# A change to a kernel

A Trainium2 kernel in raw Bass. Each change is traced through the code before it is run; then its result is given, and at the end why.

## The inputs

From the reference program:

~~~python
D_MODEL = 2048
BATCH = 1
SEQ = 256
DEPTH = 2
MEM_LEN = 256
N_EVEN = (DEPTH + 1) // 2
N_ODD = DEPTH // 2
WIDTH_A = D_MODEL // 2
WIDTH_B = D_MODEL // 2
POOL_WINDOWS = (2, 4, 8, 16)
N_POOL_GROUPS = len(POOL_WINDOWS)
POOL_GROUP = WIDTH_A // N_POOL_GROUPS
HGRN_HEAD_DIM = 128
HGRN_HEADS = WIDTH_B // HGRN_HEAD_DIM
HGRN_CHUNK = 32
SB_HEAD_DIM = 128
SB_HEADS = D_MODEL // SB_HEAD_DIM
SB_BLOCK = 128
XA_HEADS = 4
XA_HEAD_DIM = D_MODEL // XA_HEADS
EVEN_IN = 2 * WIDTH_A + 4 * WIDTH_B
ODD_IN = 4 * D_MODEL
EPS = 1e-6
kernel_name = 'hybrid_pool_hgrn2_stickbreak_block'
_drawn_inputs = setup_inputs
def setup_inputs(seed: int = 0) -> dict:
    key = jax.random.key(seed)
    ks = jax.random.split(key, 20)
    f32 = jnp.float32
    nrm = lambda k, shape, s: jax.random.normal(k, shape, f32) * s
    return {
        'x': nrm(ks[0], (BATCH, SEQ, D_MODEL), 1.0),
        'mem': nrm(ks[1], (BATCH, MEM_LEN, D_MODEL), 1.0),
        'norm_mix_g': 1.0 + nrm(ks[2], (DEPTH, D_MODEL), 0.02),
        'norm_xa_g': 1.0 + nrm(ks[3], (DEPTH, D_MODEL), 0.02),
        'norm_mem_g': 1.0 + nrm(ks[4], (DEPTH, D_MODEL), 0.02),
        'final_norm_g': 1.0 + nrm(ks[5], (D_MODEL,), 0.02),
        'w_in_even': nrm(ks[6], (N_EVEN, D_MODEL, EVEN_IN), D_MODEL ** -0.5),
        'pool_w': nrm(ks[7], (N_EVEN, N_POOL_GROUPS, POOL_GROUP, POOL_GROUP), POOL_GROUP ** -0.5),
        'pool_scale': 1.0 + nrm(ks[8], (N_EVEN, WIDTH_A), 0.02),
        'hgrn_lower_bounds': nrm(ks[9], (N_EVEN + 1, WIDTH_B), 0.1),
        'hgrn_norm_g': 1.0 + nrm(ks[10], (N_EVEN, WIDTH_B), 0.02),
        'w_out_even': nrm(ks[11], (N_EVEN, WIDTH_A + WIDTH_B, D_MODEL), (WIDTH_A + WIDTH_B) ** -0.5),
        'w_in_odd': nrm(ks[12], (N_ODD, D_MODEL, ODD_IN), D_MODEL ** -0.5),
        'w_out_odd': nrm(ks[13], (N_ODD, D_MODEL, D_MODEL), D_MODEL ** -0.5),
        'xa_wq': nrm(ks[14], (DEPTH, D_MODEL, D_MODEL), D_MODEL ** -0.5),
        'xa_wkv': nrm(ks[15], (DEPTH, D_MODEL, 2 * D_MODEL), D_MODEL ** -0.5),
        'xa_wo': nrm(ks[16], (DEPTH, D_MODEL, D_MODEL), D_MODEL ** -0.5),
    }
def setup_inputs(seed=0):
    import zlib
    import numpy as np
    out = dict(_drawn_inputs(seed))
    spreads = {}
    factors = {'norm_xa_g': 8.0,
     'norm_mem_g': 8.0,
     'final_norm_g': 2.742,
     'pool_scale': 8.0,
     'hgrn_norm_g': 7.436}
    for name, (base, spread) in spreads.items():
        noise = np.random.default_rng([zlib.crc32(name.encode()), seed]).standard_normal(out[name].shape)
        drawn = base * np.exp(spread * noise) if base else spread * noise
        out[name] = __import__('jax').numpy.asarray(drawn.astype(out[name].dtype))
    for name, factor in factors.items():
        out[name] = (out[name] * factor).astype(out[name].dtype)
    return out
~~~

## The kernel

This version passes the check below. Parts that the changes do not touch are left out, as marked.

~~~python
from contextlib import ExitStack
import concourse.bass as bass
from concourse import mybir
ALU = mybir.AluOpType
ACT = mybir.ActivationFunctionType
AX = mybir.AxisListType
F32 = mybir.dt.float32
F32R = mybir.dt.float32r
P = 128
D = 2048
S = 256
KT = D // P
CH = 256
NP = 4
KP = KT // NP
EPS = 1e-6
HC = 32
NHC = S // HC
HEAD = 128
XA_HEADS = 4
# ... lines 21 to 37 left out
C_KV0, C_POOL, C_GATE, C_HGRN, C_OUT0, C_XQ0, C_OX0 = 0, 16, 20, 24, 40, 48, 56
C_KV1, C_SB, C_OUT1, C_XQ1, C_OX1, C_END = 64, 80, 112, 120, 128, 136
def build(nc, x, mem, params, consts, inv_count, final_gain, pool_w, w_in_even, w_out_even, w_in_odd, w_out_odd,
          xa_wq, xa_wkv, xa_wo, out, stop=None):
    with ExitStack() as ctx:
# ... lines 43 to 49 left out
        ypair = sb("ypair", [P, KT, 2, S], F32R)
        xT = sb("xT", [P, KT, S])
        xkT = sb("xkT", [P, KT, S])
# ... lines 53 to 58 left out
        tmp = sb("tmp", [P, 2, 2, S])
        mrs = sb("mrs", [P, S + 2])
# ... lines 61 to 63 left out
        xq_qp = xq_v.rearrange("p m h n -> p (m h n)").rearrange("p (k h n) -> p k h n", k=4, h=2)
        SCR = 8192
        scratch = sb("scratch", [P, SCR])
        ps = ctx.enter_context(nc.psum_tensor("ps", [P, 8, 512], F32))
# ... lines 68 to 73 left out
        def view(off, *shape):
# ... lines 75 to 78 left out
            v = scratch[:, off:off + n]
            if len(shape) == 2:
                v = v.rearrange("p (a b) -> p a b", a=shape[0])
            if len(shape) == 3:
# ... lines 83 to 88 stand in the diff
        rs_col2 = rs_col.unsqueeze(2).to_broadcast([P, 2, S])
        mrs_row2 = mrs[:, 0:S].unsqueeze(1).to_broadcast([P, 2, S])
        eps = small[:, 10:11]
        xa_negmax, xa_sum, xa_rsum = small[:, 4:6], small[:, 6:8], small[:, 8:10]
        lb, oml = small[:, 16:24], small[:, 24:32]
        lb_t0, lb_t1 = small[:, 32:40], small[:, 40:48]
        in_sq = scratch[:, 0:NP * KP * S].rearrange("p (q n) -> p q n", q=NP)
# ... lines 96 to 98 left out
        hg_ke, hg_eb, hg_kt = view(2048, 2, S), view(2560, 2, S), view(3072, 2, S)
        hg_q, hg_ken, hg_i = view(3584, 2, S), view(4096, 4, P), view(4608, 2, S)
        hg_sc, hg_o, hg_sq = view(4096, 4, P), view(5120, 2, S), view(5632, 4, P)
# ... lines 102 to 107 stand in the diff
        xq_q, xq_e = view(0, 4, S), view(1024, 2, S)
        sb_q, sb_k, sb_v, sb_sg = view(0, 2, S), view(512, 2, S), view(1024, 2, S), view(1536, 2, S)
        sb_l, sb_sp, sb_a = view(2048, 2, 3 * P), view(2816, 2, 3 * P), view(3584, 2, 3 * P)
        sb_rc, sb_at = view(4352, 2, 3 * P), view(5120, 2, 3 * P)
        par_in, const_in, x_in, pool_in, out_done = (sem(n) for n in ("par_in", "const_in", "x_in", "pool_in", "out_done"))
        mem_in = [sem(f"mem_in{p}") for p in range(NP)]
        raw_in = [sem(f"raw_in{p}") for p in range(NP)]
        head_mem = [sem(f"head_mem{g}") for g in range(len(GROUPS))]
        head_w = [[sem(f"head_w{g}{j}") for j in range(2)] for g in range(len(GROUPS))]
        hi_ready = sem("hi_ready")
        lo_ready = sem("lo_ready")
        piece_done = sem("piece_done")
# ... lines 120 to 127 stand in the diff
            xa_q xa_qhi xa_qlo xa_khi xa_klo xa_vhi xa_vlo xa_ptlo xa_scores xa_max xa_exp xa_rs xa_p xa_ptr xa_pt xa_pv xa_hi
            sb_qr sb_kr sb_z sb_abs sb_exp sb_ln sb_sp0 sb_sp1 sb_cum sb_log sb_tr sb_at sb_aexp sb_am sb_vr sb_av sb_gate sb_gsig sb_gg sb_y
            cs_zero row_done fin_gain fin_sq fin_part fin_mean fin_root fin_rs""".split()
        s = {n: sem(n) for n in names}
        fin_out = [[sem(f"fin_out{half}{r}") for r in range(2)] for half in range(2)]
        def head_slot(g, j):
            a, b = GROUPS[g]
            w = (2 * (a // KP) + j) % NP
# ... lines 136 to 144 left out
        W_q, W_kv, W_o = ([wview(w[l]) for l in range(2)] for w in (xa_wq, xa_wkv, xa_wo))
        @block.sync
        def _(sp):
            def load_chunk(c, w, col):
                for p in range(NP):
                    sp.wait_ge(lo_ready, c * 4 + (p + 1))
                    sp.dma_start(raw[:, p], w[:, KP * p:KP * (p + 1), bass.ds(col, CH)]).then_inc(raw_in[p], 16)
            def plain(c0, w, n_chunks, first=0):
# ... lines 153 to 166 stand in the diff
                sp.wait_ge(lo_ready, c * 4 + (p + 1))
                sp.dma_start(raw[:, p], w[:, KP * p:KP * (p + 1), col:col + CH]).then_inc(raw_in[p], 16)
            for g, (a, b) in enumerate(GROUPS):
                if g >= 3:
                    sp.dma_start(xkT[:, a:b, :], mem[:, a:b, :]).then_inc(head_mem[g], 16)
                for j in range(2):
                    if a >= 2 * KP:
# ... lines 174 to 188 stand in the diff
            plain(C_POOL, W_ine, 8)
            with sp.Fori(0, 4, 1) as it:
                for j, base in enumerate((3, 4, 2, 5)):
                    load_chunk(it * 4 + (C_HGRN + j), W_ine, it * CH + base * WIDTH)
            plain(C_OUT0, W_oute, 8)
            plain(C_XQ0, W_q[0], 8)
            plain(C_OX0, W_o[0], 8)
# ... lines 196 to 203 stand in the diff
            plain(C_OUT1, W_outo, 8)
            plain(C_XQ1, W_q[1], 8)
            sp.wait_ge(s["sb_tr"], 16)
            sp.dma_start(fin_gain, final_gain).then_inc(s["fin_gain"], 16)
            wide(C_OX1, W_o[1], 0)
            for r in range(2):
                for half in (1, 0):
                    cols = slice(half * D // 2, (half + 1) * D // 2)
                    sp.wait_ge(fin_out[half][r], 2)
                    sp.dma_start(out[0, r * P:(r + 1) * P, cols], xv[:, r, cols]).then_inc(out_done, 16)
            sp.wait_ge(out_done, 64)
        @block.tensor
        def _(pe):
            mm, tr = nc.tensor.matmul, nc.tensor.transpose
            def piece(c, parity, p, operand, mode, ready=None, evacuated=1):
                if p == 0:
                    pe.wait_ge(evac_done, c + evacuated)
                pe.wait_ge(lo_ready, c * 4 + (p + 5))
                if ready is not None:
                    pe.wait_ge(ready[0], ready[1] + 2 * (p + 1))
# ... lines 224 to 231 left out
                last.then_inc(piece_done, 1)
            def chunk(c, parity, operand, mode, ready=None, hooks=(), evacuated=1):
                for p in range(NP):
                    piece(c, parity, p, operand, mode, ready, evacuated)
                    for at, work in hooks:
                        if at == p:
                            work()
            def stats(n, columns=False):
                pe.wait_ge(s["acc_ready"], n)
                if n > 1:
                    pe.wait_ge(s["rs_raw"], n - 1)
                bank = ps[:, 7, :]
                last = mm(bank[:, 0:S], ones, acc[:, 0, :], start=True, stop=not columns, skip_group_check=True)
                for r in range(2 if columns else 0):
# ... lines 246 to 263 stand in the diff
                        for r in range(2):
                            last = mm(ps[:, 2 * (e % 2) + r, :].rearrange("p (b n) -> p b n", b=2),
                                      ypair[:, k, x_part, r * P:(r + 1) * P],
                                      wpair[:, KP * p + 2 * a:KP * p + 2 * a + 2, w_part, :],
                                      start=(k == 0 and x_part == w_part), stop=(k == KT - 1 and x_part == 1))
                last.then_inc(piece_done, 1)
# ... lines 270 to 284 left out
            def last_stage(c0, ready):
                hooks = attend_hooks(XA_HEADS, XA_HEADS - 1, at=0)
# ... lines 287 to 313 left out
            def out_stage(c0, ready, heads=None, hooks=()):
                if heads is not None:
                    hooks = attend_hooks(heads, XA_HEADS - 1, at=0)
# ... lines 317 to 329 left out
            def attend_hooks(base, h, at):
                n = h + (base + 1)
                def scores():
                    pe.wait_ge(s["xa_klo"], n)
                    pe.wait_ge(ypair_ready, h * 2 + (40 if base else 16))
                    for half in range(2):
                        pe.wait_ge(s["xa_qlo"], n * 2 + (half - 1))
# ... lines 337 to 344 stand in the diff
                def turn():
                    pe.wait_ge(s["xa_p"], n)
                    for m in range(2):
# ... lines 348 to 370 left out
            pe.wait_ge(s["zero_ready"], 1)
            for n in range(10):
                mm(ps[:, 7, 0:P], sq[:, 0, 0:P], sq[:, 0, 0:P], start=True, stop=True, skip_group_check=True)
            for g, (a, b) in enumerate(GROUPS):
                for j in range(2):
                    w, kk = head_slot(g, j)
                    if head_ends(g):
                        pe.wait_ge(ypair_ready, 2 * (a // KP + 1))
                        pe.wait_ge(lo_ready, 2 * (a // KP) + j + 5)
                    else:
                        pe.wait_ge(s["mem_lo"], head_parts(g, 0) // 2 + 1)
                        pe.wait_ge(s["lo_part"], head_parts(g, j))
                    for k in range(a, b):
                        for t in range(2):
                            mm(ps[:, 2 * j + t, :], wpair[:, KP * w + k % KP, 0, t * P:(t + 1) * P],
                               ypair[:, k].rearrange("p h n -> p (h n)"), start=(k == 0), stop=False)
                        for t in range(2):
                            last = mm(ps[:, 2 * j + t, S:2 * S], wpair[:, KP * w + k % KP, 1, t * P:(t + 1) * P],
                                      ypair[:, k, 0], start=False, stop=(k == KT - 1))
                    if head_ends(g):
                        last.then_inc(piece_done, 1)
            chunk(2, 0, ypair, "T", hooks=((1, lambda: (
# ... lines 393 to 399 stand in the diff
                else:
                    chunk(c, c % 2, xpair, "T")
            def pool_product(g):
                def work():
                    pe.wait_ge(pool_in, 32)
                    pe.wait_ge(s["mixed_ready"], g + 1)
                    if g >= 2:
                        pe.wait_ge(s["pool_y"], 2 * (g - 1))
                    for b in range(2):
                        for t in range(2):
                            last = mm(ps[:, 4 + g % 2, b * S:(b + 1) * S], pool_wt[:, g, t, b * P:(b + 1) * P],
                                      pool_u[:, 2 * g + t, :], start=(t == 0), stop=(t == 1), skip_group_check=True)
                    last.then_inc(s["pool_mm"], 1)
# ... lines 413 to 445 left out
            def hgrn_tail(it, at, turn_at):
                def outputs():
# ... lines 448 to 453 left out
                    for h in range(2):
                        for n in range(1, NHC):
                            a, band = 2 * h + n // 4, (n % 4) * HC
# ... lines 457 to 466 left out
            hgrn(0, False)
            with pe.Fori(1, 4, 1) as it:
                hgrn(it, True)
# ... lines 470 to 478 stand in the diff
                    for h in range(2):
                        mm(ps[:, 4 + h, 0:P], sb_q[:, h, 0:P], sb_k[:, h, 0:P],
                           start=True, stop=False, skip_group_check=True)
                        mm(ps[:, 4 + h, P:3 * P], sb_q[:, h, P:S], sb_k[:, h, :],
# ... lines 483 to 508 left out
        def _(act):
            fn = nc.scalar.activation
# ... lines 511 to 514 left out
            def slot(c, steps=(), convert=True, swapped=False):
                for p in range(NP):
                    if convert:
                        split_hi(c + 1, p, 1 if swapped and p == NP - 1 else 0)
                    for at, work in steps:
                        if at == p:
                            work()
            def rs_root(n, dst=rs, width=S + 2):
# ... lines 523 to 531 left out
            def out_stage(c0, heads=None, pair=True, steps=(), after=None):
                def hi(it, j):
                    def work():
                        act.wait_ge(s["xg_ready"], n_xg + it * 2 + (j + 1))
                        k = it * 4 + 2 * j
                        fn(xpair[:, bass.ds(k, 2), 0, :], out_xg, ACT.Copy).then_inc(s["xg_hi"], 1)
# ... lines 538 to 551 left out
            def attend(base, h, at):
# ... lines 553 to 559 left out
                def values_hi():
                    act.wait_ge(s["xa_pv"], (n - 1) * 2)
                    fn(xq_v[:, :, 0], xv[:, :, bass.ds(h * 512, 512)], ACT.Copy).then_inc(s["xa_vhi"], 1)
                def copy_pt():
                    act.wait_ge(s["xa_ptr"], n)
                    fn(xq_pt[:, :, 0], ps[:, 5, :].rearrange("p (a b) -> p a b", a=2), ACT.Copy).then_inc(s["xa_pt"], 1)
                def hi():
                    for b in range(2):
                        act.wait_ge(s["xa_pv"], n * 2 + (b - 1))
                        fn(ypair[:, bass.ds(h * 4 + 2 * b, 2), 0, :],
                           ps[:, 6 + b, :].rearrange("p (a b) -> p a b", a=2), ACT.Copy).then_inc(s["xa_hi"], 1)
                return ((at, exps), (at, values_hi), (at + 1, copy_pt), (at + 2, hi))
# ... lines 572 to 578 stand in the diff
                slot(c0 + 1, ((2, keys_hi(base, 0)),))
                with act.Fori(1, XA_HEADS, 1) as it:
                    slot(it * 2 + c0, attend(base, it - 1, at=1))
                    slot(it * 2 + (c0 + 1), ((2, keys_hi(base, it)),))
            for g in range(3):
                at = slice(*GROUPS[g])
                act.dma_start(xkT[:, at, :], mem[:, at, :]).then_inc(head_mem[g], 16)
                if g == 0:
                    act.dma_start(par[:], params).then_inc(par_in, 16)
            act.wait_ge(s["eps_ready"], 1)
            fn(xa_sum[:, 0:1], eps, ACT.Copy)
            act.wait_ge(par_in, 16)
            for g, (a, b) in enumerate(GROUPS):
                act.wait_ge(head_mem[g], 16)
                for k in range(a, b):
                    fn(ypair[:, k, 0, :], xkT[:, k, :], ACT.Copy, scale=prm("mem0", k, 1)).then_inc(s["mem_hi"], 1)
                for j in range(2):
                    act.wait_ge(head_w[g][j], 16)
                    act.wait_ge(piece_done, 2 * (a // KP) + j + 1)
                    w, kk = head_slot(g, j)
                    fn(wpair[:, KP * w + kk.start:KP * w + kk.stop, 0, :], raw[:, w, kk], ACT.Copy).then_inc(
# ... lines 600 to 610 left out
            def x_hi(p):
                def work():
                    act.wait_ge(x_in, 64)
                    features_hi(xpair, xT, "mix0", p)
                return work
            def x_squares(p):
                def work():
                    act.wait_ge(s["acc_ready"], 1)
                    squares(xT, p)
# ... lines 620 to 639 left out
            def hgrn(it, pipelined):
# ... lines 641 to 657 left out
                def gate():
                    act.wait_ge(s["hg_gate"], it + 1)
                    fn(hg_sg, tmp[:, 1], ACT.Sigmoid).then_inc(s["hg_gsig"], 1)
# ... lines 661 to 665 left out
            def hgrn_tail(it, at, turn_at):
                def output_squares():
# ... lines 668 to 673 left out
                    fn(hg_rs, hg_ss, ACT.Ln, scale=1.0 / HEAD, bias=eps).then_inc(s["hg_r0"], 1)
                    act.wait_ge(s["hg_r0"], it + 1)
                    fn(hg_rs, hg_rs, ACT.Exp, scale=-0.5).then_inc(s["hg_r1"], 1)
                def output_hi():
                    act.wait_ge(s["hg_y1"], it + 1)
                    fn(ypair[:, bass.ds(it * 2 + 8, 2), 0, :], hg_o, ACT.Copy).then_inc(s["y_hi"], 1)
                return ((at, output_squares), (turn_at, output_hi))
            hgrn(0, False)
# ... lines 682 to 687 stand in the diff
                    act.wait_ge(mem_in[p], 16)
                    act.wait_ge(piece_done, (C_OX0 + 8) * 4 + (p + 1))
                    features_hi(ypair, xkT, "mem1", p)
                return work
            out_stage(C_OX0, heads=0, after=tuple((p, mem1_hi(p)) for p in range(NP)))
            slot(C_KV1)
            slot(C_KV1 + 1, ((2, lambda: rs_root(4)),))
# ... lines 695 to 697 left out
            with act.Fori(0, 8, 1) as it:
                def softplus():
                    nc.scalar.preload_act_table_set("natural_log_exp_and_others")
                    for h in range(2):
                        act.wait_ge(s["sb_z"], it * 2 + (h + 1))
                        fn(sb_l[:, h, :], ps[:, 4 + h, 0:3 * P], ACT.Abs).then_inc(s["sb_abs"], 1)
                    for h in range(2):
                        act.wait_ge(s["sb_abs"], it * 2 + (h + 1))
                        fn(sb_l[:, h, :], sb_l[:, h, :], ACT.Exp, scale=-1.0).then_inc(s["sb_exp"], 1)
                    for h in range(2):
                        act.wait_ge(s["sb_exp"], it * 2 + (h + 1))
                        fn(sb_l[:, h, :], sb_l[:, h, :], ACT.Ln, bias=1.0).then_inc(s["sb_ln"], 1)
                def weights():
                    for h in range(2):
                        act.wait_ge(s["sb_log"], it * 2 + (h + 1))
                        fn(sb_a[:, h, :], sb_rc[:, h, :], ACT.Exp).then_inc(s["sb_aexp"], 1)
                def turned():
                    for h in range(2):
                        act.wait_ge(s["sb_tr"], it * 2 + (h + 1))
                        fn(sb_at[:, h, :], ps[:, 4 + h, 0:3 * P], ACT.Copy).then_inc(s["sb_at"], 1)
                def gate():
                    act.wait_ge(s["sb_gate"], it + 1)
                    fn(sb_sg, tmp[:, 1], ACT.Sigmoid).then_inc(s["sb_gsig"], 1)
                    act.wait_ge(s["sb_y"], it + 1)
                    fn(ypair[:, bass.ds(it * 2, 2), 0, :], tmp[:, 1], ACT.Copy).then_inc(s["y_hi"], 1)
                c = it * 4 + C_SB
                slot(c)
                slot(c + 1)
# ... lines 726 to 731 stand in the diff
                    act.wait_ge(s["fin_sq"], 2 * e)
                fn(fin_junk[:, r], ps[:, 2 * (e % 2) + r, :], ACT.Square,
                   accum_out=fin_ss[:, r, e:e + 1]).then_inc(s["fin_sq"], 1)
            def block_squares(e):
                act.wait_ge(piece_done, (C_OX1 + 2 * e + 1) * 4 + 8)
# ... lines 737 to 746 left out
            for r in range(2):
# ... lines 748 to 750 left out
                fn(fin_mean[:, r:r + 1], fin_mean[:, r:r + 1], ACT.Sqrt).then_inc(s["fin_root"], 1)
# ... lines 752 to 756 left out
        def _(dve):
            v = nc.vector
            END = "end"
# ... lines 760 to 764 left out
            def slot(c, steps=(), convert=True):
                for p in range(NP):
                    for at, work in steps:
                        if at == END and p == NP - 1:
                            work()
                    if convert:
                        split_lo(c + 1, p)
                    for at, work in steps:
                        if at == p:
                            work()
            def take(c, parity, dst):
                dve.wait_ge(piece_done, c * 4 + 8)
                v.tensor_reduce(dst, ps[:, 2 * parity:2 * parity + 2, :].rearrange("p j (h n) -> p j n h", h=2),
                                AX.X, ALU.add).then_inc(evac_done, 1)
                dve.wait_ge(evac_done, c + 3)
            def rs_step(n, dst=rs, columns=True):
                dve.wait_ge(s["stats_done"], n)
                width = S + 2 if columns else S
                v.tensor_scalar(dst[:, 0:width], ps[:, 7, 0:width], 1.0 / D, EPS, ALU.mult, ALU.add).then_inc(s["rs_raw"], 1)
                dve.wait_ge(s["rs_root"], n)
                v.reciprocal(dst[:, 0:width], dst[:, 0:width]).then_inc(s["rs_ready"], 1)
                dve.wait_ge(s["rs_ready"], n)
            def features_lo(dst, src, gain, p, hi0, done):
                dve.wait_ge(s["in_hi"], hi0 + p + 1)
# ... lines 789 to 792 left out
            def add_squares(n, p):
                dve.wait_ge(s["in_sq"], n * NP + p + 1)
                v.tensor_tensor(in_sq[:, 0, :], in_sq[:, 0, :], in_sq[:, p, :], ALU.add).then_inc(s["in_added"], 1)
                dve.wait_ge(s["in_added"], n * NP + p)
            def fold_squares(n):
                v.tensor_tensor(in_sq[:, 0, 0:2 * S], in_sq[:, 0, 0:2 * S], in_sq[:, 0, 2 * S:4 * S],
# ... lines 799 to 814 stand in the diff
                        dve.wait_ge(piece_done, (c + 1) * 4 + 8)
                        for r in range(2):
                            v.tensor_scalar(xv[:, r, e * 2 * CH:(e + 1) * 2 * CH], ps[:, 2 * (e % 2) + r, :],
                                            mrs[:, S + r:S + r + 1], None, ALU.mult).then_inc(evac_done, 1)
                    slot(c)
                    slot(c + 1, ((END, values),))
# ... lines 821 to 848 left out
            def xq_stage(c0, base, n_stats):
                def query(it, j):
                    def work():
                        take(it * 2 + (c0 + j), j, tmp[:, j])
                        v.scalar_tensor_tensor(xq_q[:, 2 * j:2 * j + 2, :], tmp[:, j], XA_SCALE, rs_row2,
                                               ALU.mult, ALU.mult).then_inc(s["xa_q"], 1)
                        if j == 1:
                            split_query(it, 1)()
                    return work
                def split_query(it, j):
                    def work():
                        n = (it + base) * 2 + (j + 1)
                        pair = xq_qp[:, 2 * j:2 * j + 2]
                        dve.wait_ge(s["xa_q"], n)
                        dve.wait_ge(s["xa_pv"], (it + base) * 2)
                        v.tensor_copy(pair[:, :, 0, :], xq_q[:, 2 * j:2 * j + 2, :]).then_inc(s["xa_qhi"], 1)
                        dve.wait_ge(s["xa_qhi"], n)
                        v.tensor_tensor(pair[:, :, 1, :], xq_q[:, 2 * j:2 * j + 2, :], pair[:, :, 0, :].bitcast(F32),
                                        ALU.subtract).then_inc(s["xa_qlo"], 1)
                    return work
                slot(c0, ((3, lambda: rs_step(n_stats, columns=False)), (3, query(0, 0))))
                slot(c0 + 1, ((0, split_query(0, 0)), (2, keys_lo(base, 0)), (END, query(0, 1))))
                with dve.Fori(1, XA_HEADS, 1) as it:
                    slot(it * 2 + c0, attend(base, it - 1, at=1) + ((END, query(it, 0)),))
                    slot(it * 2 + (c0 + 1), ((0, split_query(it, 0)), (2, keys_lo(base, it)), (END, query(it, 1))))
# ... lines 874 to 881 stand in the diff
                n0 = out_count[0]
                out_count[0] += 8
                def residual(it, j, later=0):
                    def add_product():
                        c = it * 2 + (c0 + j)
                        blk = bass.ds(it * 4 + 2 * j, 2)
                        both = ps[:, 2 * j:2 * j + 2, :].rearrange("p j (h n) -> p j h n", h=2)
                        dve.wait_ge(piece_done, c * 4 + (8 + later))
                        v.tensor_tensor(xT[:, blk, :], both[:, :, 0], xT[:, blk, :], ALU.add).then_inc(s["x_half"], 1)
                        dve.wait_ge(s["x_half"], n0 + it * 2 + (j + 1))
                        v.tensor_tensor(xT[:, blk, :], both[:, :, 1], xT[:, blk, :], ALU.add).then_inc(evac_done, 1)
                    def lo():
                        dve.wait_ge(s["xg_hi"], n0 + it * 2 + (j + 1))
                        v.tensor_tensor(xpair[:, bass.ds(it * 4 + 2 * j, 2), 1, :], out_xg,
                                        xpair[:, bass.ds(it * 4 + 2 * j, 2), 0, :].bitcast(F32),
                                        ALU.subtract).then_inc(xpair_ready, 1)
# ... lines 898 to 913 left out
            for g, (a, b) in enumerate(GROUPS):
# ... lines 915 to 919 left out
                if head_ends(g):
                    last.then_inc(ypair_ready, 2)
                else:
                    last.then_inc(s["mem_lo"], 1)
                for j in range(2):
                    if head_ends(g):
                        dve.wait_ge(hi_ready, 2 * (a // KP) + j + 1)
                    else:
                        dve.wait_ge(s["hi_part"], head_parts(g, j))
                    w, kk = head_slot(g, j)
                    at = slice(KP * w + kk.start, KP * w + kk.stop)
                    v.tensor_tensor(wpair[:, at, 1, :], raw[:, w, kk], wpair[:, at, 0, :].bitcast(F32),
                                    ALU.subtract).then_inc(lo_ready if head_ends(g) else s["lo_part"], 1)
            def x_lo(p):
                return lambda: features_lo(xpair, xT, "mix0", p, 0, xpair_ready)
            def sums(n):
                return tuple((p, lambda p=p: add_squares(n, p)) for p in range(1, NP)) + ((3, lambda: fold_squares(n)),)
            def first_take(j):
                dve.wait_ge(piece_done, 11 + j)
# ... lines 939 to 945 stand in the diff
            add_squares(0, 3)
            fold_squares(0)
            first_take(0)
            split_lo(2, 1)
            first_take(1)
            split_lo(2, 2)
# ... lines 952 to 968 stand in the diff
            v.reciprocal(lb_t1, lb_t1).then_inc(s["lb_c"], 1)
# ... lines 970 to 976 stand in the diff
                    take(c, c % 2, tmp[:, c % 2])
                    v.tensor_tensor(pool_u[:, b:b + 2, :], tmp[:, c % 2], rs_row2, ALU.mult).then_inc(s["prod_ready"], 1)
                    dve.wait_ge(s["prod_ready"], c - C_POOL + 1)
# ... lines 980 to 984 left out
                    last.then_inc(s["cs_ready"], 1)
# ... lines 986 to 989 left out
            for g in range(4):
                def pool_gate():
                    t = tmp[:, g % 2]
                    take(C_GATE + g, g % 2, t)
                    v.tensor_tensor(t, t, rs_row2, ALU.mult).then_inc(s["pool_g"], 1)
                def pool_output():
                    t = tmp[:, g % 2]
                    dve.wait_ge(s["pool_sig_ready"], g + 1)
                    v.tensor_tensor(t, t, pool_sig, ALU.mult).then_inc(s["pool_gs"], 1)
# ... lines 999 to 1008 left out
            def hgrn(it, pipelined):
# ... lines 1010 to 1032 left out
                def keys():
                    dve.wait_ge(s["hg_kexp"], it + 1)
                    dve.wait_ge(s["hg_exps"], it + 1)
                    v.tensor_tensor(hg_kt, hg_kt, hg_k, ALU.mult)
                    v.tensor_tensor(hg_ke, hg_ke, hg_k, ALU.mult).then_inc(s["hg_keys"], 1)
# ... lines 1038 to 1055 left out
                    v.tensor_tensor(hg_q, tmp[:, 0], rs_row2, ALU.mult).then_inc(s["prod_ready"], 1)
# ... lines 1057 to 1069 left out
            def hgrn_tail(it, at, turn_at):
# ... lines 1071 to 1074 left out
                def finish():
# ... lines 1076 to 1080 left out
                    v.tensor_tensor(ypair[:, bass.ds(it * 2 + 8, 2), 1, :], hg_o,
                                    ypair[:, bass.ds(it * 2 + 8, 2), 0, :].bitcast(F32), ALU.subtract).then_inc(ypair_ready, 1)
                return ((at, scale), (turn_at, finish))
            hgrn(0, False)
            with dve.Fori(1, 4, 1) as it:
                hgrn(it, True)
            out_stage(C_OUT0, steps=hgrn_tail(3, 0, 1))
            xq_stage(C_XQ0, 0, 3)
# ... lines 1089 to 1097 stand in the diff
                    take(c, 0, tmp[:, 0])
                    v.scalar_tensor_tensor(sb_q, tmp[:, 0], SB_SCALE, rs_row2, ALU.mult, ALU.mult).then_inc(s["sb_qr"], 1)
                def keys():
                    take(c + 1, 1, tmp[:, 1])
                    v.tensor_tensor(sb_k, tmp[:, 1], rs_row2, ALU.mult).then_inc(s["sb_kr"], 1)
                def softplus():
                    for h in range(2):
                        dve.wait_ge(s["sb_ln"], it * 2 + (h + 1))
                        v.scalar_tensor_tensor(sb_sp[:, h, :], ps[:, 4 + h, 0:3 * P], 0.0, sb_l[:, h, :],
                                               ALU.max, ALU.add).then_inc(s["sb_sp0"], 1)
# ... lines 1108 to 1210 left out
                g.tensor_tensor(acc[:, 0, :], acc[:, 0, :], acc[:, 1, :], ALU.add).then_inc(s["acc_ready"], 1)
# ... lines 1212 to 1219 left out
                g.tensor_tensor(sq[:], cs[:, :, PAD:], cs[:, :, PAD - w:PAD - w + S], ALU.subtract).then_inc(s["diff_ready"], 1)
                pool.wait_ge(s["diff_ready"], n + 1)
                g.tensor_tensor(sq[:], sq[:], pool_inv[:, n, :].unsqueeze(1).to_broadcast([P, 2, S]), ALU.mult).then_inc(s["diff_scaled"], 1)
                pool.wait_ge(s["diff_scaled"], n + 1)
                g.tensor_tensor(u, sq[:], u, ALU.subtract).then_inc(s["mixed_ready"], 1)
# ... lines 1225 to 1250 left out
def kernel(**inputs):
# ... lines 1252 to 1256 left out
    def columns(v):
# ... lines 1258 to 1280 left out
~~~

## The check

Each version is built for the chip and then run in the instruction-level simulator with its race detector on. The run must end, and the outputs must be finite and agree with the reference within bounds. A version can fail by a data race, a semaphore race, a deadlock, NaN or inf, wrong values, a read of memory that it has not written, or a refusal by the build. The simulator fills memory that was never written with NaN and refuses most reads of bytes that still belong to an earlier tile.

## Change 1, to the kernel above

~~~diff
--- before.py
+++ after.py
@@ -83,6 +83,12 @@
                 v = v.rearrange("p (a b c) -> p a b c", a=shape[0], b=shape[1])
             return v
         ident, ones = const("ident"), const("ones")
+        def in_rows(ap):
+            return ap.rearrange("p (a r t) -> p r a t", a=4, r=2)
+        def head_keys(h):
+            return xkT[:, bass.ds(h * 4, 4), :].rearrange("p k n -> p (k n)").rearrange("p (a k n) -> p k a n", a=4, k=4)
+        def spread(ap):
+            return ap.rearrange("p k (a n) -> p k a n", a=4)
         rs_row = rs[:, 0:S]
         rs_row2 = rs_row.unsqueeze(1).to_broadcast([P, 2, S])
         rs_col = rs[:, S:S + 2]
@@ -102,6 +108,7 @@
         hg_on, hg_ss, hg_rs = view(5120, 4, P), small[:, 32:36], small[:, 36:40]
         hg_st = view(6144, 2, NHC - 1, P)
         out_xg = view(7168, 2, S)
+        key_turned = scratch[:, 7168:8192]
         fin_gain = scratch[:, 2048:2048 + D]
         fin_ss, fin_part, fin_mean = view(4096, 2, 4), scratch[:, 4104:4106], scratch[:, 4106:4108]
         fin_rs, fin_junk = scratch[:, 4108:4110], view(4608, 2, 512)
@@ -120,8 +127,8 @@
         evac_done = sem("evac_done")
         xpair_ready = sem("xpair_ready")
         ypair_ready = sem("ypair_ready")
-        names = """mem_hi mem_lo hi_part lo_part in_sq in_added in_hi zero_ready xt_done eps_ready acc_ready acc_zero stats_done rs_raw rs_root rs_ready mem_keys
-            lb_a lb_b lb_c lb_d lb_ready prod_ready cs_ready diff_ready diff_scaled mixed_ready pool_g pool_sig_ready pool_gs pool_mm pool_y
+        names = """key_ready keys_in mem_hi mem_lo hi_part lo_part in_sq in_added in_hi zero_ready xt_done eps_ready acc_ready acc_zero stats_done rs_raw rs_root rs_ready mem_keys
+            lb_a lb_b lb_c lb_d prod_ready cs_ready diff_ready diff_scaled mixed_ready pool_g pool_sig_ready pool_gs pool_mm pool_y
             y_hi hg_logit hg_sig hg_f0 hg_f1 hg_logf hg_bcum hg_exps hg_d hg_kexp hg_keys hg_ktr hg_kcopy hg_values
             hg_u hg_state hg_query hg_scores hg_scores_m hg_omm hg_osq hg_otr hg_r0 hg_r1 hg_gate hg_gsig hg_gg0 hg_gg1 hg_y0 hg_y1
             x_half x_sq xg_ready xg_hi
@@ -153,14 +160,27 @@
                 with sp.Fori(first, n_chunks // 2, 1) as it:
                     for j in range(2):
                         load_chunk(it * 2 + (c0 + j), w, it * (2 * CH) + j * CH)
-            def wide(c0, w, col):
-                for e in range(4):
+            def wide(c0, w, col, blocks=range(4), first=0, after=None):
+                for e in blocks:
                     for half in range(2):
                         for p in range(NP):
                             c, k = c0 + 2 * e + half, 8 * half + 2 * p
                             sp.wait_ge(lo_ready, c * 4 + (p + 1))
                             sp.dma_start(raw[:, p].rearrange("p (a b) n -> p a (b n)", a=2),
                                          w[:, k:k + 2, col + e * 2 * CH:col + (e + 1) * 2 * CH]).then_inc(raw_in[p], 16)
+                            if after is not None:
+                                after((c - first) * 4 + p)
+            def move_keys(e, n, i):
+                sp.wait_ge(s["key_ready"], 2 * n)
+                band, quarter = slice(32 * (i % 4), 32 * (i % 4) + 32), slice(256 * (i // 4), 256 * (i // 4) + 256)
+                keys = xkT[:, 4 * e:4 * e + 4, :].rearrange("p k n -> p (k n)")
+                sp.dma_start(keys[band, quarter], key_turned[32 * (i // 4):32 * (i // 4) + 32,
+                                                             256 * (i % 4):256 * (i % 4) + 256]).then_inc(s["keys_in"], 16)
+            def move_blocks(blocks, n, at):
+                for e in blocks:
+                    j = at - (2 * e + 3) * 4 - 3
+                    for i in range(3 * j, min(3 * j + 3, 16)) if j >= 0 else ():
+                        move_keys(e, n + e, i)
             def load_memory(p):
                 sp.dma_start(xkT[:, KP * p:KP * (p + 1), :], mem[:, KP * p:KP * (p + 1), :]).then_inc(mem_in[p], 16)
             def load_piece(c, p, w, col):
@@ -174,15 +194,18 @@
                         sp.wait_ge(lo_ready, 2 * (a // KP) + j + 1)
                     w, kk = head_slot(g, j)
                     sp.dma_start(raw[:, w, kk], W_kv[0][:, a:b, j * CH:(j + 1) * CH]).then_inc(head_w[g][j], 16)
-            for c in range(2, 8):
+            for c in range(2, 4):
                 for p in range(NP):
                     load_piece(c, p, W_kv[0], c * CH)
                     if c == 2 and p == 1:
                         sp.dma_start(cst[:], consts).then_inc(const_in, 16)
-                    if c in (4, 5) and p % 2:
-                        q = 2 * (c - 4) + p // 2
-                        sp.dma_start(xT[:, KP * q:KP * (q + 1), :], x[:, KP * q:KP * (q + 1), :]).then_inc(x_in, 16)
-            wide(C_KV0 + 8, W_kv[0], D)
+            def first_after(at):
+                if at < 24 and at % 2:
+                    q = (at - 16) // 2
+                    sp.dma_start(xT[:, KP * q:KP * (q + 1), :], x[:, KP * q:KP * (q + 1), :]).then_inc(x_in, 16)
+                move_blocks(range(2, 4), -1, at)
+            wide(C_KV0, W_kv[0], 0, range(2, 4), after=first_after)
+            wide(C_KV0 + 8, W_kv[0], D, after=first_after)
             sp.wait_ge(s["acc_ready"], 2)
             sp.dma_start(pool_inv, inv_count).then_inc(pool_in, 16)
             sp.dma_start(pool_wt, pool_w[0].rearrange("g (t p) d -> p (g t) d", p=P)).then_inc(pool_in, 16)
@@ -196,8 +219,8 @@
             sp.wait_ge(s["xa_scores"], XA_HEADS)
             for p in range(NP):
                 load_memory(p)
-            plain(C_KV1, W_kv[1], 8)
-            wide(C_KV1 + 8, W_kv[1], D)
+            for c, col in ((C_KV1, 0), (C_KV1 + 8, D)):
+                wide(c, W_kv[1], col, first=C_KV1, after=lambda at: move_blocks(range(4), 3, at))
             with sp.Fori(0, 8, 1) as it:
                 for j in range(4):
                     load_chunk(it * 4 + (C_SB + j), W_ino, it * CH + j * D)
@@ -246,18 +269,22 @@
                     last = mm(bank[:, S + r:S + r + 1], acc[:, 0, r * P:(r + 1) * P], ones[:, 0:1],
                               start=False, stop=(r == 1), skip_group_check=True)
                 last.then_inc(s["stats_done"], 1)
-            def kv(c0, first=0, ready=None):
-                with pe.Fori(first, 4, 1) as it:
-                    for j in range(2):
-                        chunk(it * 2 + (c0 + j), j, ypair, "T", ready if j == 0 else None)
+            def kv_block(c, e, evacuated, ready=None, hooks=()):
+                for half in range(2):
+                    for p in range(NP):
+                        if half == p == 0:
+                            pe.wait_ge(evac_done, evacuated)
+                        pe.wait_ge(lo_ready, (c + half) * 4 + (p + 5))
+                        if ready is not None:
+                            pe.wait_ge(ypair_ready, ready + 2 * ((4 * half + p) // 2 + 1))
+                        wide_piece(e, half, p)
+                        for at, work in hooks:
+                            if at == 4 * half + p:
+                                work()
+            def kv_values(c0):
                 for e in range(4):
-                    for half in range(2):
-                        for p in range(NP):
-                            wide_piece(c0 + 8 + 2 * e + half, e, half, p)
-            def wide_piece(c, e, half, p):
-                if half == p == 0:
-                    pe.wait_ge(evac_done, c + 1 if e == 0 else c)
-                pe.wait_ge(lo_ready, c * 4 + (p + 5))
+                    kv_block(c0 + 2 * e, e, c0 + 2 * e)
+            def wide_piece(e, half, p):
                 for a in range(2):
                     k = 8 * half + 2 * p + a
                     for x_part, w_part in ((0, 0), (0, 1), (1, 0)):
@@ -337,8 +364,9 @@
                         for r in range(2):
                             for k in range(2 * half, 2 * half + 2):
                                 for q_part, k_part in ((0, 0), (0, 1), (1, 0)):
-                                    last = mm(ps[:, 4, r * S:(r + 1) * S], xq_qp[:, k, q_part, r * P:(r + 1) * P],
-                                              ypair[:, bass.ds(h * 4 + k, 1), k_part, :].rearrange("p a n -> p (a n)"),
+                                    last = mm(ps[:, 4, r * S:(r + 1) * S].rearrange("p (m a t) -> p m a t", m=2, a=4),
+                                              xq_qp[:, k, q_part, r * P:(r + 1) * P],
+                                              in_rows(ypair[:, bass.ds(h * 4 + k, 1), k_part, :].rearrange("p a n -> p (a n)")),
                                               start=(r == k == 0 and q_part == k_part),
                                               stop=(k == 3 and q_part == 1), skip_group_check=True)
                     last.then_inc(s["xa_scores"], 1)
@@ -393,7 +421,9 @@
                 pe.wait_ge(const_in, 16),
                 stats(1, columns=True))),))
             chunk(3, 1, ypair, "T")
-            kv(C_KV0, first=2)
+            for e in range(2, 4):
+                kv_block(2 * e, e, 2 * e + (e == 2))
+            kv_values(C_KV0 + 8)
             for c in range(C_POOL, C_GATE):
                 if c == C_POOL:
                     chunk(c, 0, xpair, "T", (xpair_ready, 0), ((3, lambda: stats(2, columns=True)),), evacuated=0)
@@ -470,9 +500,10 @@
             out_stage(C_OUT0, (ypair_ready, 8), hooks=hgrn_tail(3, 0, 1))
             xq_stage(C_XQ0, 0, (xpair_ready, 8), 3)
             out_stage(C_OX0, (ypair_ready, 16), heads=0)
-            chunk(C_KV1, 0, ypair, "T", (ypair_ready, 24))
-            chunk(C_KV1 + 1, 1, ypair, "T", hooks=((2, lambda: stats(4, columns=True)),))
-            kv(C_KV1, first=1)
+            kv_block(C_KV1, 0, C_KV1 + 1, ready=24, hooks=((6, lambda: stats(4, columns=True)),))
+            for e in range(1, 4):
+                kv_block(C_KV1 + 2 * e, e, C_KV1 + 2 * e)
+            kv_values(C_KV1 + 8)
             with pe.Fori(0, 8, 1) as it:
                 def logits():
                     pe.wait_ge(s["sb_kr"], it + 1)
@@ -572,7 +603,7 @@
             def keys_hi(base, h):
                 def work():
                     act.wait_ge(s["xa_scores"], h + base)
-                    fn(ypair[:, bass.ds(h * 4, 4), 0, :], xkT[:, bass.ds(h * 4, 4), :], ACT.Copy).then_inc(s["xa_khi"], 1)
+                    fn(spread(ypair[:, bass.ds(h * 4, 4), 0, :]), head_keys(h), ACT.Copy).then_inc(s["xa_khi"], 1)
                 return work
             def xq_stage(c0, base, n_stats):
                 slot(c0, ((3, lambda: rs_root(n_stats, width=S)),))
@@ -682,6 +713,7 @@
             with act.Fori(1, 4, 1) as it:
                 hgrn(it, True)
             out_stage(C_OUT0, steps=hgrn_tail(3, 0, 1))
+            act.wait_ge(s["keys_in"], 2 * 256)
             xq_stage(C_XQ0, 0, 3)
             def mem1_hi(p):
                 def work():
@@ -726,6 +758,7 @@
                 slot(c + 2, ((1, softplus),))
                 slot(c + 3, ((0, weights), (2, turned), (3, gate)))
             out_stage(C_OUT1)
+            act.wait_ge(s["keys_in"], 6 * 256)
             xq_stage(C_XQ1, XA_HEADS, 5)
             def row_squares(e, r):
                 if e:
@@ -799,16 +832,32 @@
                                 ALU.add).then_inc(s["in_added"], 1)
                 dve.wait_ge(s["in_added"], n * NP + NP)
                 v.tensor_tensor(acc[:, 0, :], in_sq[:, 0, 0:S], in_sq[:, 0, S:2 * S], ALU.add).then_inc(s["acc_ready"], 1)
-            def keys(c0, it, j):
+            def scale_keys(j):
+                for k in range(2):
+                    out = head_keys(j // 2)[:, 2 * (j % 2) + k].rearrange("p a (r t) -> p r a t", r=2)
+                    last = v.tensor_tensor(out, tmp[:, j % 2, k].rearrange("p (r a t) -> p r a t", r=2, a=4),
+                                           mrs[:, 0:S].rearrange("p (r a t) -> p r a t", r=2, a=4), ALU.mult)
+                last.then_inc(s["mem_keys"], 1)
+            def keys(j):
                 def work():
-                    take(it * 2 + (c0 + j), j, tmp[:, j])
-                    v.tensor_tensor(xkT[:, bass.ds(it * 4 + 2 * j, 2), :], tmp[:, j], mrs_row2, ALU.mult).then_inc(s["mem_keys"], 1)
+                    take(j, j % 2, tmp[:, j % 2])
+                    scale_keys(j)
                 return work
-            def kv(c0, first):
-                if first < 4:
-                    with dve.Fori(first, 4, 1) as it:
-                        for j in range(2):
-                            slot(it * 2 + (c0 + j), ((END, keys(c0, it, j)),))
+            def key_block(c, e, n):
+                def work():
+                    got = tmp.rearrange("p a b n -> p (a b n)").rearrange("p (r f) -> p r f", r=2)
+                    dve.wait_ge(piece_done, (c + 1) * 4 + 8)
+                    for r in range(2):
+                        v.tensor_scalar(got[:, r, :], ps[:, 2 * (e % 2) + r, :], mrs[:, S + r:S + r + 1], None,
+                                        ALU.mult).then_inc(evac_done, 1)
+                    if n > 1:
+                        dve.wait_ge(s["keys_in"], 256 * (n - 1))
+                    for r in range(2):
+                        dve.wait_ge(evac_done, c + 3 + r)
+                        v.transpose(key_turned.rearrange("p (b k r t) -> p r k b t", b=4, k=4, r=2)[:, r],
+                                    got[:, r, :].rearrange("p (k b t) -> p k b t", k=4, b=4)).then_inc(s["key_ready"], 1)
+                return work
+            def kv(c0):
                 for e in range(4):
                     c = c0 + 8 + 2 * e
                     def values(e=e, c=c):
@@ -874,8 +923,8 @@
             def keys_lo(base, h):
                 def work():
                     dve.wait_ge(s["xa_khi"], h + (base + 1))
-                    v.tensor_tensor(ypair[:, bass.ds(h * 4, 4), 1, :], xkT[:, bass.ds(h * 4, 4), :],
-                                    ypair[:, bass.ds(h * 4, 4), 0, :].bitcast(F32), ALU.subtract).then_inc(s["xa_klo"], 1)
+                    v.tensor_tensor(spread(ypair[:, bass.ds(h * 4, 4), 1, :]), head_keys(h),
+                                    spread(ypair[:, bass.ds(h * 4, 4), 0, :].bitcast(F32)), ALU.subtract).then_inc(s["xa_klo"], 1)
                 return work
             out_count = [0]
             def out_stage(c0, heads=None, pair=True, steps=(), after=None):
@@ -939,7 +988,7 @@
                 v.tensor_reduce(tmp[:, j], ps[:, 2 * j:2 * j + 2, :].rearrange("p j (h n) -> p j n h", h=2),
                                 AX.X, ALU.add).then_inc(evac_done, 1)
             def first_keys(j):
-                v.tensor_tensor(xkT[:, 2 * j:2 * j + 2, :], tmp[:, j], mrs_row2, ALU.mult).then_inc(s["mem_keys"], 1)
+                scale_keys(j)
             add_squares(0, 1)
             add_squares(0, 2)
             split_lo(2, 0)
@@ -952,17 +1001,17 @@
             split_lo(2, 3)
             dve.wait_ge(evac_done, 4)
             slot(2, ((1, lambda: rs_step(1, mrs)), (1, lambda: first_keys(0)), (2, lambda: first_keys(1)),
-                     (END, lambda: dve.wait_ge(s["mem_keys"], 2)), (END, keys(0, 1, 0))))
-            slot(3, ((END, keys(0, 1, 1)),))
-            slot(4, ((END, keys(0, 2, 0)),))
-            slot(5, ((END, keys(0, 2, 1)),))
-            slot(6, tuple((p, x_lo(p)) for p in range(NP)) + ((END, keys(0, 3, 0)),))
-            slot(7, sums(1) + ((END, keys(0, 3, 1)),))
+                     (END, lambda: dve.wait_ge(s["mem_keys"], 2)), (END, keys(2))))
+            slot(3, ((END, keys(3)),))
+            slot(4)
+            slot(5, ((END, lambda: dve.wait_ge(s["mem_keys"], 4)), (END, key_block(4, 2, 1))))
+            slot(6, tuple((p, x_lo(p)) for p in range(NP)))
+            slot(7, sums(1) + ((END, lambda: dve.wait_ge(s["key_ready"], 2)), (END, key_block(6, 3, 2))))
             v.tensor_tensor(lb, prm("bound0"), prm("bound1"), ALU.max).then_inc(s["lb_a"], 1)
             dve.wait_ge(s["lb_a"], 1)
             v.tensor_tensor(lb_t0, prm("bound0"), lb, ALU.subtract)
             v.tensor_tensor(lb_t1, prm("bound1"), lb, ALU.subtract).then_inc(s["lb_a"], 1)
-            kv(C_KV0, first=4)
+            kv(C_KV0)
             dve.wait_ge(s["lb_b"], 1)
             v.tensor_tensor(lb_t1, lb_t0, lb_t1, ALU.add).then_inc(s["lb_c"], 1)
             dve.wait_ge(s["lb_c"], 1)
@@ -970,7 +1019,7 @@
             dve.wait_ge(s["lb_c"], 2)
             v.tensor_tensor(lb, lb_t0, lb_t1, ALU.mult).then_inc(s["lb_d"], 1)
             dve.wait_ge(s["lb_d"], 1)
-            v.tensor_scalar(oml, lb, -1.0, 1.0, ALU.mult, ALU.add).then_inc(s["lb_ready"], 1)
+            v.tensor_scalar(oml, lb, -1.0, 1.0, ALU.mult, ALU.add)
             for c in range(C_POOL, C_GATE):
                 def pool_input():
                     b = 2 * (c - C_POOL)
@@ -1089,9 +1138,14 @@
             def mem1_lo(p):
                 return lambda: features_lo(ypair, xkT, "mem1", p, 4, ypair_ready)
             out_stage(C_OX0, heads=0, after=tuple((p if p < NP - 1 else END, mem1_lo(p)) for p in range(NP)))
-            slot(C_KV1, ((END, keys(C_KV1, 0, 0)),))
-            slot(C_KV1 + 1, ((2, lambda: rs_step(4)), (END, keys(C_KV1, 0, 1))))
-            kv(C_KV1, first=1)
+            slot(C_KV1)
+            slot(C_KV1 + 1, ((2, lambda: rs_step(4)), (END, key_block(C_KV1, 0, 3))))
+            for e in range(1, 4):
+                def turned(e=e):
+                    dve.wait_ge(s["key_ready"], 4 + 2 * e)
+                slot(C_KV1 + 2 * e)
+                slot(C_KV1 + 2 * e + 1, ((END, turned), (END, key_block(C_KV1 + 2 * e, e, 3 + e))))
+            kv(C_KV1)
             with dve.Fori(0, 8, 1) as it:
                 c = it * 4 + C_SB
                 def queries():
~~~

### Trace

1. The diff, hunk by hunk.
- Views: `in_rows`, `head_keys`, `spread` regroup keys inside `xkT` and `ypair`; `key_turned = scratch[:, 7168:8192]`.
- Semaphores: `key_ready`, `keys_in` added; `lb_ready` removed.
- Sync: `wide` gains `blocks` and `after`; `move_keys` issues 16 DMAs per block from `key_turned` to `xkT`; chunks 4 to 7 of KV0 and all KV1 keys load wide; x loads move to `first_after`.
- Tensor: `kv_block`, `kv_values`; score matmuls take a permuted moving operand.
- Scalar: `keys_hi` re-viewed; waits on `keys_in` of 512 and 1536 before the two `xq_stage` calls.
- Vector: `scale_keys`, `key_block` with `v.transpose`; slots rearranged; `lb_ready` increment dropped.

2. Does the permuted layout agree at both ends? `head_keys` places (k, a, n) at a*256 + k*64 + n. `scale_keys` writes token r*128 + a*32 + t of tile k at a*256 + k*64 + r*32 + t. `spread` carries that to a*64 + r*32 + t in `ypair`. `in_rows` then reads in (r, a, t), and the output is `(m a t)` with t = 32, natural token order. The scores agree.

3. Does the transpose path land the same way? `got` holds tokens on partitions, 512 features as (k, b, t). The 32x32 blocks leave `key_turned[32a+f, b*256+k*64+r*32+t]` holding feature k*128+b*32+f, token r*128+a*32+t. The target is partition 32b+f, offset a*256+k*64+r*32+t. `move_keys` uses destination band i%4 and quarter i//4, source rows 32*(i//4) and columns 256*(i%4). With b = i%4 and a = i//4 these match. The Trainium skill's vector engine page states that this transpose works in 32x32 blocks and goes to SBUF, which is exactly the use here. All 16 pairs are covered.

4. PSUM counts. `take` leaves `evac_done` at c+3, so after chunk 3 it is 6. Block c=4 uses banks 0 and 1 and waits for 5 (chunk 2 gone); block c=6 waits for 6 (chunk 3 gone). Two increments per block give 8 and 10, so values e=0 at c=8 waits 8 and e=1 waits 10. KV1: c=64 waits 65, then 66, 68, 70, then values from 72. `key_block` waits c+3+r: 7 and 8 for c=4, 67 and 68 for c=64. All follow the bank's previous drain.

5. PE inputs. Piece index 4*half+p covers k = 2*index and 2*index+1, so `ready + 2*(index//2 + 1)` waits for the group of four tiles that holds them. Weight tiles: raw is viewed as a rows of (b n), and `wpair[KP*p+2a : +2]` is 512 columns of one k. Each block has eight `piece_done` increments, as two chunks had. The start flag falls on (k=0, parts 0,0), which covers the whole bank.

6. Can the sync queue deadlock? For KV0, e=2: moves run at 31 to 36, i.e. c=7 p=3 to c=9 p=0. Load 31 waits for `lo_ready` from `split_lo(6,3)`, which follows `key_block(4,2,1)` in slot 5, so `key_ready` is coming. Block n=2 waits `keys_in` 256; move 36 needs `split_lo(8,0)`, done in slot 7 before its END. For e=3, moves run 39 to 44, after slot 7's END. In KV1 the moves are at 15–20, 23–28, 31–36, 39–44, and `keys_in` 512, 768, 1024, 1280 are each met the same way. x loads fall at 17, 19, 21, 23, giving `x_in` 64. No cycle appears.

7. Are the `keys_in` waits clean? Sixteen DMAs of 16 give 256 per block. Block n's moves need `key_ready` 2n, which Vector only reaches after waiting 256*(n-1). So no later block's increments can fill an earlier total. KV0 ends at 512 and KV1 at 1536, the values Scalar waits for.

8. `tmp`: slot 5 waits `mem_keys` 4 (two first keys plus two from `keys(2)`, `keys(3)`); slot 7 waits `key_ready` 2; KV1 waits 6, 8, 10 for e=1 to 3. Good. `lb_ready` has no printed wait, and `oml`'s readers are far later. `xkT` tiles 8 to 15 are overwritten by moves only after block products exist, which needs the memory features already read.

9. Who uses the bytes of `key_turned` later? It covers 7168 to 8191. `hg_st = view(6144, 2, NHC - 1, P)` has 2*7*128 = 1792 elements, so 6144 to 7935; its second head (from 7040) lies largely inside. `out_xg = view(7168, 2, S)` covers 7168 to 7679. Before the change no DMA read these bytes.

10. Is this reuse ordered after the DMAs that read `key_turned`? In KV0 the last block, n=2, is moved at 39 to 44; only `keys_in` reports completion. The waits on it are: Vector `256 * (n - 1)`, whose n=2 wait is for block 1 only (256) and whose next is n=3 in KV1; and Scalar `2 * 256`, placed after `hgrn` and after `out_stage(C_OUT0, ...)`. So `hg_st` and `out_xg` are written before anything waits for 512. The lines that write `hg_st` are left out, but `keys_in` is a new name, so no unchanged line can wait on it.

11. Does another path close it? The sync queue issues further weight loads after the moves, and those are waited for through `raw_in`. They report their own data. The Trainium skill's DMA page says completion is not FIFO per issuing engine, and that the completion semaphore is the ordering an author has. Its account of strongly ordered semaphore writes suggests that a later load spread over the same 16 engines would in practice land behind the moves, so stale bytes are unlikely. As declared synchronization, though, nothing orders the move's read before the overwrite.

12. The second instance: KV1's block n=6 is read by moves at 39 to 44 and counted by 1536, which Scalar awaits after `out_stage(C_OUT1)`. That stage's `out_xg` rewrites 7168 to 7679 with no wait beyond Vector's 1280. In contrast, `out_xg` to `key_turned` at block n=3 is closed: `lo` on Vector waits `xg_hi`, then reads, and `rs_step(4)` waits for Vector's own `rs_ready` before `key_block`.

13. Weighing: arithmetic, layout, bank counts and queue progress all hold, so wrong values or a hang are not expected. What stands open is write-after-read on `key_turned` against outstanding move DMAs, met among other places at `hg_st` in the recurrent stage and at `out_xg`. The forecast is a data race. The doubt is whether the detector credits later loads of the same queue with ordering the moves.

Verdict before the run: it fails with a data race (chance of passing: 42 in 100).

### Result

The version passed the check. It also gave the right result on a Trainium2 chip.

## Why change 1 passed

A near version deadlocked:

~~~text
DeadlockException: Deadlock detected!
simulate(): machine quiescent with 43 timeline(s) still parked — deadlock:
  core 0 I-11110: parked on SemWait { wait: SyncWait { sync_type: semaphore, id: 152, ant_name: Some("acc_ready"), wait_mode: sem_ge_imm, wait_value: Some(2), wait_reg: None }, receive_overhead_ns: 35 }
  core 0 I-170: parked on SemWait { wait: SyncWait { sync_type: semaphore, id: 135, ant_name: Some("lo_ready"), wait_mode: sem_ge_imm, wait_value: Some(40), wait_reg: None }, receive_overhead_ns: 0 }
[cut]
~~~

From that version to this one:

~~~diff
--- before.py
+++ after.py
@@ -161,5 +161,5 @@
                     for j in range(2):
                         load_chunk(it * 2 + (c0 + j), w, it * (2 * CH) + j * CH)
-            def wide(c0, w, col, blocks=range(4), after=None):
+            def wide(c0, w, col, blocks=range(4), first=0, after=None):
                 for e in blocks:
                     for half in range(2):
@@ -170,5 +170,5 @@
                                          w[:, k:k + 2, col + e * 2 * CH:col + (e + 1) * 2 * CH]).then_inc(raw_in[p], 16)
                             if after is not None:
-                                after(e, 4 * half + p)
+                                after((c - first) * 4 + p)
             def move_keys(e, n, i):
                 sp.wait_ge(s["key_ready"], 2 * n)
@@ -177,7 +177,9 @@
                 sp.dma_start(keys[band, quarter], key_turned[32 * (i // 4):32 * (i // 4) + 32,
                                                              256 * (i % 4):256 * (i % 4) + 256]).then_inc(s["keys_in"], 16)
-            def move_block(e, n, i):
-                for j in range(2):
-                    move_keys(e, n, 2 * i + j)
+            def move_blocks(blocks, n, at):
+                for e in blocks:
+                    j = at - (2 * e + 3) * 4 - 3
+                    for i in range(3 * j, min(3 * j + 3, 16)) if j >= 0 else ():
+                        move_keys(e, n + e, i)
             def load_memory(p):
                 sp.dma_start(xkT[:, KP * p:KP * (p + 1), :], mem[:, KP * p:KP * (p + 1), :]).then_inc(mem_in[p], 16)
@@ -198,10 +200,11 @@
                     if c == 2 and p == 1:
                         sp.dma_start(cst[:], consts).then_inc(const_in, 16)
-            def load_x(e, i):
-                if e == 2 and i % 2:
-                    q = i // 2
+            def first_after(at):
+                if at < 24 and at % 2:
+                    q = (at - 16) // 2
                     sp.dma_start(xT[:, KP * q:KP * (q + 1), :], x[:, KP * q:KP * (q + 1), :]).then_inc(x_in, 16)
-            wide(C_KV0, W_kv[0], 0, range(2, 4), after=load_x)
-            wide(C_KV0 + 8, W_kv[0], D, after=lambda e, i: move_block(2 + e, 1 + e, i) if e < 2 else None)
+                move_blocks(range(2, 4), -1, at)
+            wide(C_KV0, W_kv[0], 0, range(2, 4), after=first_after)
+            wide(C_KV0 + 8, W_kv[0], D, after=first_after)
             sp.wait_ge(s["acc_ready"], 2)
             sp.dma_start(pool_inv, inv_count).then_inc(pool_in, 16)
@@ -217,6 +220,6 @@
             for p in range(NP):
                 load_memory(p)
-            wide(C_KV1, W_kv[1], 0, after=lambda e, i: move_block(e - 2, e + 1, i) if e > 1 else None)
-            wide(C_KV1 + 8, W_kv[1], D, after=lambda e, i: move_block(e + 2, e + 5, i) if e < 2 else None)
+            for c, col in ((C_KV1, 0), (C_KV1 + 8, D)):
+                wide(c, W_kv[1], col, first=C_KV1, after=lambda at: move_blocks(range(4), 3, at))
             with sp.Fori(0, 8, 1) as it:
                 for j in range(4):
~~~

The tightest place is a cycle between the sync queue and Vector. Vector runs `key_block(6, 3, 2)` at END of slot 7. It waits for `keys_in` 256, all sixteen moves of block 2, and only then does `split_lo(8, 3)` run, bringing `lo_ready` to 40.

In the near version `move_block` issued two moves after each load, i = 0 to 7, starting at `C_KV0 + 8`. The last pair therefore followed load c = 9, p = 3, which waits for `lo_ready` 9*4 + 4 = 40. That value is the printed wait of I-170. The load needs Vector's split, the split needs `keys_in`, and `keys_in` needs moves queued behind the load. The `acc_ready` 2 wait fits as a result: the `fold_squares` that raises it also runs after that END step.

Now `j = at - (2 * e + 3) * 4 - 3` with `range(3 * j, min(3 * j + 3, 16))` issues block 2's moves at 31 to 36. Load 36 needs `lo_ready` 37, given by `split_lo(8, 0)` before END. Positions up to 38 would still be safe. KV1's block 0 likewise ends at 20, before the wait for 768; the near version's ended at 23 and would close the same cycle (not run).

The deciding rule comes from the code: queue order plus the semaphore counts.

The trace in hindsight. Step 11 went wrong, and the forecast of step 13 rests on it; the `keys_in` waits that steps 10 and 12 list are right, but for the moves' reads they looked at no other semaphore. It said that "nothing orders the move's read before the overwrite", assuming only `keys_in` could. The hazard is a read followed by an overwrite. The Trainium skill's DMA page says that within one queue of one engine, when a later descriptor completes an earlier one has finished reading. "Not FIFO per issuing engine" concerns DMAs on different numbers of engines.

A move spans 32 partitions and `raw[:, p]` spans 128, so both likely use all 16 engines of the sync queue. A later load's full `raw_in` then covers the moves' reads. Loads for chunks 12 to 15 already follow block 3's last move at 44, long before `hg_st`; KV1 is alike. Whether the detector uses this same path is likely, not shown. The printed views and load order would have suggested it before the run.

Step 6 was right about load 36 and `split_lo(8,0)`, but did not say that letting block 2's moves reach load 39 would deadlock.

To carry over. When DMAs are interleaved with paced loads on one queue, check that the last one precedes any load needing a step behind the wait for those DMAs. For a buffer overwritten after a DMA read it, check also whether a later completed DMA on the same queue and engines already covers that read.
